# A change to a kernel

A Trainium2 kernel in raw Bass. Each change is traced through the code before it is run; then its result is given, and at the end why.

## The inputs

From the reference program:

~~~python
D_MODEL = 1024
BATCH = 1
SEQ = 512
DEPTH = 1
CHUNK = 64
Q_BLOCK = 128
EPS = 1e-6
H_A = 4
DH_A = 64
W_A = H_A * 2 * DH_A
H_B = 8
DH_B = 64
W_B = H_B * DH_B
H_I = 4
D_I = 64
TOPK_MAX = 256
N_MEM = 256
H_X = 4
DH_X = D_MODEL // H_X
N_GROUPS = 4
EXP_PER_GROUP = 8
N_EXPERTS = N_GROUPS * EXP_PER_GROUP
TOP_K_INNER = 2
D_EXPERT = 512
MOE_BLOCK = 256
IN_WIDTHS = (H_A * 2 * DH_A, H_A * 2 * DH_A, H_A * 2 * DH_A, H_B * DH_B, DH_B, DH_B, H_I * D_I, D_I, H_I)
D_IN = sum(IN_WIDTHS)
IN_SPLITS = tuple(sum(IN_WIDTHS[:i + 1]) for i in range(len(IN_WIDTHS) - 1))
kernel_name = "hybrid_diff_dsa_hiermoe_block"
_drawn_inputs = setup_inputs
def setup_inputs(seed: int = 0) -> dict:
    key = jax.random.key(seed)
    ks = jax.random.split(key, 32)
    def nrm(k, shape, scale):
        return jax.random.normal(k, shape, jnp.float32) * scale
    def gain(k, shape):
        return 1.0 + 0.02 * jax.random.normal(k, shape, jnp.float32)
    L, D = DEPTH, D_MODEL
    return {
        "x": nrm(ks[0], (BATCH, SEQ, D), 1.0),
        "mem": nrm(ks[1], (BATCH, N_MEM, D), 1.0),
        "mix_norm": gain(ks[2], (L, D)),
        "w_in": nrm(ks[3], (L, D, D_IN), D ** -0.5),
        "lam_q1": nrm(ks[4], (L, DH_A), 0.1),
        "lam_k1": nrm(ks[5], (L, DH_A), 0.1),
        "lam_q2": nrm(ks[6], (L, DH_A), 0.1),
        "lam_k2": nrm(ks[7], (L, DH_A), 0.1),
        "diff_subln": gain(ks[8], (L, 2 * DH_A)),
        "w_branch_a": nrm(ks[9], (L, W_A, D), W_A ** -0.5),
        "w_branch_b": nrm(ks[10], (L, W_B, D), W_B ** -0.5),
        "w_gate": nrm(ks[11], (L, D, 2 * D), D ** -0.5),
        "b_gate": nrm(ks[12], (L, 2 * D), 0.02),
        "w_out": nrm(ks[13], (L, D, D), D ** -0.5),
        "cross_norm": gain(ks[14], (L, D)),
        "mem_norm": gain(ks[15], (L, D)),
        "w_cq": nrm(ks[16], (L, D, D), D ** -0.5),
        "w_ckv": nrm(ks[17], (L, D, 2 * D), D ** -0.5),
        "w_co": nrm(ks[18], (L, D, D), D ** -0.5),
        "ffn_norm": gain(ks[19], (L, D)),
        "w_group": nrm(ks[20], (L, D, N_GROUPS), D ** -0.5),
        "b_group": nrm(ks[21], (L, N_GROUPS), 0.01),
        "w_router": nrm(ks[22], (L, D, N_EXPERTS), D ** -0.5),
        "b_router": nrm(ks[23], (L, N_EXPERTS), 0.01),
        "w1": nrm(ks[24], (L, N_EXPERTS, D, D_EXPERT), D ** -0.5),
        "w3": nrm(ks[25], (L, N_EXPERTS, D, D_EXPERT), D ** -0.5),
        "w2": nrm(ks[26], (L, N_EXPERTS, D_EXPERT, D), D_EXPERT ** -0.5),
        "final_norm": gain(ks[27], (D,)),
    }
def setup_inputs(seed=0):
    import zlib
    import numpy as np
    out = dict(_drawn_inputs(seed))
    spreads = {}
    factors = {'lam_q2': 2.759,
     'b_gate': 4.429,
     'cross_norm': 6.169,
     'mem_norm': 8.0,
     'b_group': 56.736,
     'b_router': 33.808,
     'final_norm': 9.706,
     'ffn_norm': 8.0}
    for name, (base, spread) in spreads.items():
        noise = np.random.default_rng([zlib.crc32(name.encode()), seed]).standard_normal(out[name].shape)
        drawn = base * np.exp(spread * noise) if base else spread * noise
        out[name] = __import__('jax').numpy.asarray(drawn.astype(out[name].dtype))
    for name, factor in factors.items():
        out[name] = (out[name] * factor).astype(out[name].dtype)
    return out
~~~

## The kernel

This version passes the check below. Parts that the changes do not touch are left out, as marked.

~~~python
import math
import concourse.bass as bass
from concourse import mybir
EPS = 1e-6
D = 1024
SEQ = 512
P = 128
KT = D // P
TT = SEQ // P
CHUNK = 64
H_A, DH_A = 4, 64
H_B, DH_B = 8, 64
# ... lines 13 to 17 left out
DH_X = D // H_X
# ... lines 19 to 35 left out
def build(nc, x, mem, mix_norm, w_in, lam_q1, lam_k1, lam_q2, lam_k2, diff_subln, w_branch_a, w_branch_b,
# ... lines 37 to 45 left out
    def at(name, shape, dtype, start, offset=0):
        return nc.alloc_sbuf_tensor_at(name, shape, dtype, offset=start + offset)
    KB = 1024
    R_RAW = region(48 * KB)
# ... lines 50 to 52 left out
    R_C = region(41 * KB)
    R_H = region(16 * KB)
# ... lines 55 to 77 left out
    vbwi = at("vbwi", [DH_B + H_I, SEQ], f32, R_B)
    qaT = at("qaT", [P, H_A, SEQ], f32, R_C)
    kaT = at("kaT", [P, H_A, SEQ], f32, R_C, 8 * KB)
    va = at("va", [P, TT, 512], f32, R_C, 16 * KB)
    qbT = at("qbT", [P, 4, SEQ], f32, R_C, 24 * KB)
    kbT = at("kbT", [P, SEQ], f32, R_C, 32 * KB)
    kiT = at("kiT", [P, SEQ], f32, R_C, 34 * KB)
    qiT = at("qiT", [P, 2, SEQ], f32, R_C, 36 * KB)
    vb = at("vb", [P, TT, DH_B], f32, R_C, 40 * KB)
# ... lines 87 to 93 stand in the diff
    mT_lo = at("mT_lo", [P, KT, N_MEM], f32r, R_C, 24 * KB)
    vc = at("vc", [P, MT, D], f32, R_C, 32 * KB)
    oT_hi = at("oT_hi", [P, KT, SEQ], f32r, R_C, 16 * KB)
    fT = at("fT", [P, KT, SEQ], f32, R_C, 16 * KB)
    gain_f = at("gain_f", [P, D], f32, R_C)
    gain_o = at("gain_o", [P, D], f32, R_C, 4 * KB)
    RT = 1988
    rt = at("rt", [P, RT], f32, R_C, 8 * KB)
    wr = at("wr", [P, KT, NG + NE], f32, R_C, 32 * KB)
    tri = at("tri", [P, P], bf16, R_C, 40 * KB)
    ones = at("ones", [P, P], bf16, R_C, 40 * KB + 256)
# ... lines 105 to 111 stand in the diff
    sg = at("sg", [P, DE], f32, R_C, 20 * KB)
    Hs = at("Hs", [P, DE], f32, R_C, 22 * KB)
    HT = at("HT", [P, 4, P], f32, R_C, 28 * KB)
    gg = at("gg", [P, DE], f32, R_C, 30 * KB)
    Yh = at("Yh", [P, D], f32r, R_C)
    Yl = at("Yl", [P, D], f32r, R_C, 32 * KB)
    S = at("S", [P, SEQ], f32r, R_C, 39 * KB)
# ... lines 119 to 146 left out
    sbuf = [[at(f"s{a}{m}", [P, SEQ], f32, R_RAW, (32, 36, 24)[a] * KB + 2 * KB * m) for m in (0, 1)]
            for a in range(3)]
    pT = [[at(f"pT{a}{m}", [P, TT, P], f32, R_RAW, (40, 28)[a] * KB + 2 * KB * m) for m in (0, 1)]
# ... lines 150 to 163 left out
    ident = small("ident", [P, P])
    cols = small("cols", [P, 49])
# ... lines 166 to 174 left out
    ssum = small("ssum", [P, 3, 4])
    rsum = small("rsum", [P, 3, 4])
# ... lines 177 to 245 left out
    CH_G = [fm_chunk(wg, 256 * j) for j in range(8)]
# ... lines 247 to 266 left out
    A_UNITS = [("A", qt, hd) for qt in range(TT) for hd in range(H_A)]
    B_UNITS = [("B", qt, pair) for qt in range(TT) for pair in range(H_B // 2)]
    UNITS = A_UNITS + B_UNITS
    steps = [("norm", "x"), ("cols",), ("split", 0)]
    steps += [("xT", k) for k in range(KT)] + [("split", 1), ("lambda",)]
    def fm(n, js=(0, 1)):
# ... lines 273 to 276 left out
    def tm(n, kind, between=()):
# ... lines 278 to 288 left out
    steps.append(("split", CH_VBWI + 2))
# ... lines 290 to 294 left out
    for n in CH_QA + CH_KA:
        for j in (0, 1):
            steps.append(("fm", n, j))
            if j == 1:
                steps.append(("split", n + 2))
            select(2 if selecting[0][0] == "index" else 3)
    steps += [("score", 0), ("score", 1)]
    tm(CH_VA, "va", between=selecting[:4])
# ... lines 303 to 305 left out
    for n in CH_QB:
        steps.append(("fm", n, 0))
        select(3)
        if n == CH_QB[1]:
            steps.append(("fin", 0))
        steps.append(("fm", n, 1))
        steps.append(("split", n + 2))
        select(3 if n == CH_QB[0] else 1)
    YA_NORM = len(A_UNITS) + 2
    gate_tiles = [(CH_G[g // 2], g % 2) for g in range(2 * KT)]
    for u in range(len(UNITS)):
        steps.append(("tr", u))
        if u + 1 < len(UNITS):
            steps.append(("fin", u + 1))
        if u + 3 < len(UNITS):
            _, qt, _ = UNITS[u + 3]
            assert not any(q <= qt for _, q, _ in selecting) or UNITS[u + 3][0] == "A"
            steps.append(("score", u + 3))
        if u + 2 < len(UNITS):
            steps.append(("exp", u + 2))
        if u % 4 == 0 and u:
            steps.append(("split", CH_G[u // 4 - 1] + 2))
        if u < 2 * len(gate_tiles):
            n, j = gate_tiles[u // 2]
            steps.append(("fm" if u % 2 else "fm_half", n, j))
        steps.append(("av", u))
        select(1)
        if u == YA_NORM:
# ... lines 334 to 340 stand in the diff
        steps.append(("split", n + 2))
    steps.append(("norm", "mem"))
    tm(CH_WO[0], "wo0")
    tm(CH_WO[1], "wo1", between=[("mT", k) for k in range(KT // 2)])
    steps += [("mT", k) for k in range(KT // 2, KT)]
    steps.append(("norm", "h1"))
    for n in CH_CK:
        fm(n)
    tm(CH_CV[0], "vc0")
    tm(CH_CV[1], "vc1")
    steps += [("cT", k) for k in range(KT)]
    fm(CH_CQ[0])
    steps.append(("cscore", 0))
    for hx in range(1, H_X):
        n = CH_CQ[hx]
        steps.append(("fm", n, 0))
        if hx >= 2:
            steps.append(("cav", hx - 2))
        steps += [("cfin", hx - 1), ("fm", n, 1), ("ctr", hx - 1), ("split", n + 2), ("cscore", hx)]
    steps += [("cav", H_X - 2), ("cfin", H_X - 1)]
    n = CH_CO[0]
    steps += [("tm", n, "co0", 0), ("ctr", H_X - 1), ("split", n + 2), ("cav", H_X - 1),
              ("tm", n, "co0", 1), ("tmout", n, "co0"), ("split", n + 3)]
# ... lines 364 to 366 left out
    steps = [s for s in steps if s[0] != "split" or s[1] < NCH]
    steps += [("norm", "h2"), ("rank",), ("x_at",)]
    use, fills = {}, [0]
    def fill(*key):
        use[key] = (fills[0] % 8, fills[0] // 8)
        fills[0] += 1
    for s in steps:
        kind = s[0]
        if kind == "fm_half":
            fill("fm", *s[1:])
        elif s in use:
            continue
        elif kind in ("cols", "xT", "mT", "cT", "fm", "vbwi", "vbwiT", "index", "yT", "rank", "x_at", "av"):
# ... lines 380 to 388 left out
        elif kind in ("score", "tr"):
            u = UNITS[s[1]]
            for m in range(1 if (kind, u[0]) == ("tr", "A") else 2):
                fill(kind, s[1], m)
        elif kind in ("merge", "cscore", "ctr", "cav"):
            for m in (0, 1):
                fill(*s, m)
    bank_uses = [max([n + 1 for b, n in use.values() if b == bank] or [0]) for bank in range(8)]
    sem = nc.alloc_semaphore
    bank_full = [sem(f"bank_full{b}") for b in range(8)]
    bank_free = [sem(f"bank_free{b}") for b in range(8)]
    raw_loaded = [sem(f"raw_loaded{s}") for s in range(RING)]
    e_loaded = [sem(f"e_loaded{s}") for s in range(NS)]
    w_hi, w_lo, half_used = sem("w_hi"), sem("w_lo"), sem("half_used")
    in_loaded, mem_loaded, h_loaded, gain_loaded = (sem(n) for n in ("in_loaded", "mem_loaded", "h_loaded", "gain_loaded"))
    x_loaded = [sem(f"x_loaded{t}") for t in range(TT)]
    const_done, keys_copied = sem("const_done"), sem("keys_copied")
    lam_sum, lam_exp = sem("lam_sum"), sem("lam_exp")
    router_scaled = sem("router_scaled")
    n_sum, n_mean, n_root, n_out = (sem(n) for n in ("norm_sum", "norm_mean", "norm_root", "norm_out"))
# ... lines 409 to 414 stand in the diff
    slots_done = sem("slots_done")
    dve_chain, act_chain, pool_chain = sem("dve_chain"), sem("act_chain"), sem("pool_chain")
    blk_loaded, xt_done, xt_kept, e_wused = sem("blk_loaded"), sem("xt_done"), sem("xt_kept"), sem("e_wused")
    sg_done, gg_done, h_done, turned, ht_kept = sem("sg_done"), sem("gg_done"), sem("h_done"), sem("turned"), sem("ht_kept")
    y_half, yh_kept, yl_kept, s_done = sem("y_half"), sem("yh_kept"), sem("yl_kept"), sem("s_done")
    comb_made, comb_added = sem("comb_made"), sem("comb_added")
    over_loaded, over_pe, over_act, over_dve = (sem(f"over_{n}") for n in ("loaded", "pe", "act", "dve"))
    xf_stored, x_tab, x_found = sem("xf_stored"), sem("x_tab"), sem("x_found")
    diag_made, rows_made, gate_tab, gates_found = sem("diag_made"), sem("rows_made"), sem("gate_tab"), sem("gates_found")
    rows_spread = sem("rows_spread")
    cleared = sem("cleared")
    over_seen, over_clear, over_tab, over_chain = sem("over_seen"), sem("over_clear"), sem("over_tab"), sem("over_chain")
    over_found, over_x, over_link = sem("over_found"), sem("over_x"), sem("over_link")
    over_read = sem("over_read")
    out_done = sem("out_done")
    NORMS, SUM_UPTO, OUT_UPTO, NORM_NO = {}, {}, {}, {}
    for name, tiles in (("x", TT), ("ya", 1), ("mem", MT), ("h1", TT), ("h2", TT), ("out", TT)):
        NORM_NO[name] = len(NORMS) + 1 + (TT - 1 if name == "out" else 0)
        NORMS[name] = tiles
        OUT_UPTO[name] = sum(NORMS.values())
# ... lines 435 to 441 stand in the diff
    halves = [s[1] for s in steps if s[0] == "tm" and s[3] == 0]
    def used_when(n):
        if n in halves:
            return half_used, halves.index(n) + 1
# ... lines 446 to 449 left out
        elif n == CH_K:
            key = ("fm", n, 0)
        elif n in CH_BR:
            key = ("merge", n, 1, 1)
        else:
            key = ("fm", n, 1)
        return bank_full[use[key][0]], use[key][1] + 1
# ... lines 457 to 517 left out
    with block:
        @block.sync
        def _(sp):
# ... lines 521 to 567 left out
            b, n = use["tm", CH_CO[1], TT - 1]
# ... lines 569 to 590 left out
        def _(pool):
# ... lines 592 to 596 left out
            link(pool.memset(ident[:, :], 0.0))
            link(pool.affine_select(out=ident[:, :], in_=ident[:, :], compare_op=ALU.not_equal, fill=1.0,
# ... lines 599 to 604 left out
                    places = row[:, BLK * half:BLK * half + BLK].rearrange("p (x m u) -> p x m u", m=8, u=4)
                    for odd, up, base in ((0, 1, 0), (1, -1, 15)):
                        pool.iota(places[:, :, :, odd::2], pattern=[[32 * rank, 2], [up * rank, 8], [16 * rank, 2]],
                                  base=base * rank + second * half, channel_multiplier=0, allow_small_or_imprecise_dtypes=True)
            for dst, pattern, base, up in ((pairs, [[2 * BLK, NQ]], 0, 0), (odd_e, [[0, NE // 2], [1, 2]], 0, 0), (p_col, [[0, 1]], 0, 1),
# ... lines 610 to 620 stand in the diff
            link(pool.affine_select(out=tri[:, :], in_=ones[:, :], compare_op=ALU.is_gt, fill=0.0,
                                    base=0, pattern=[[1, P]], channel_multiplier=-1))
            pool.iota(rt[:, 64:64 + NE], pattern=[[1, NE]], base=0, channel_multiplier=0,
                      allow_small_or_imprecise_dtypes=True).then_inc(const_done, 1)
            def take_pair(p):
# ... lines 626 to 653 left out
        def _(act):
            def tile_of(*key):
                b, n = use[key]
                act.wait_ge(bank_full[b], n + 1)
                return ps[b]
            def freed(*key):
                return bank_free[use[key][0]]
            def copied(*key):
                b, n = use[key]
                act.wait_ge(bank_free[b], n + 1)
# ... lines 664 to 686 left out
            for s in steps:
                kind = s[0]
                if kind == "cols":
                    p = tile_of(*s)
                    act.activation(cols[:, 0:40], p[:, 0:40], ACT.Copy)
                    act.activation(cols[:, 41:49], p[:, 41:49], ACT.Copy)
                    act.activation(cols[:, 40:41], p[:, 40:41], ACT.Copy, scale=1.0 - LAMBDA_INIT).then_inc(freed(*s), 1)
# ... lines 694 to 701 left out
                elif kind == "co":
                    t = s[1]
                    if t == 0:
                        act.activation(sqr[:, 15:16], ident[:, 0:1], ACT.Sqrt)
                    act.wait_ge(n_sum, SUM_UPTO["h1"] + t)
                    copied("tm", CH_CO[1], t)
# ... lines 708 to 714 left out
                elif kind == "split":
# ... lines 716 to 720 left out
                    act.activation(whi[n % 2][:, 0:w], raw[n % RING][:, 0:w], ACT.Copy).then_inc(w_hi, 1)
                elif kind in ("xT", "mT", "cT"):
                    k = s[1]
                    ncol = N_MEM if kind == "mT" else SEQ
                    dst, g0 = {"xT": (xT_hi, 0), "mT": (mT_hi, 16), "cT": (cT_hi, 8)}[kind]
                    p = tile_of(*s)
                    if s == ("xT", 0):
                        copied("cols")
# ... lines 729 to 740 stand in the diff
                                   tile_of(*s, 0)[:, :].rearrange("p (k n) -> p k n", n=P), ACT.Copy).then_inc(freed(*s, 0), 1)
                elif kind == "fm":
                    n, j = s[1:]
                    p = tile_of(*s)
                    if n == CH_K:
                        lower, upper = slice(0, 64), slice(64, P)
                        act.activation(kbT[lower, :], p[lower, :], ACT.Copy)
                        act.activation(kiT[upper, :], p[upper, :], ACT.Copy).then_inc(freed(*s), 1)
                        copied(*s)
                        act.dma_start(kiT[lower, :], kiT[upper, :]).then_inc(keys_copied, 16)
                        act.dma_start(kbT[upper, :], kbT[lower, :]).then_inc(keys_copied, 16)
                    elif n == CH_QI:
                        act.activation(qiT[:, j, :], p[:, :], ACT.Copy).then_inc(freed(*s), 1)
                    elif n in CH_QA:
                        act.activation(qaT[:, 2 * CH_QA.index(n) + j, :], p[:, :], ACT.Copy,
                                       scale=DH_A ** -0.5).then_inc(freed(*s), 1)
                    elif n in CH_KA:
                        act.activation(kaT[:, 2 * CH_KA.index(n) + j, :], p[:, :], ACT.Copy).then_inc(freed(*s), 1)
                    elif n in CH_QB:
                        act.activation(qbT[:, 2 * CH_QB.index(n) + j, :], p[:, :], ACT.Copy,
                                       scale=DH_B ** -0.5).then_inc(freed(*s), 1)
                    elif n in CH_G:
                        g = 2 * CH_G.index(n) + j
                        act.activation(gates[:, g, :], p[:, :], ACT.Identity,
                                       bias=cols[:, 24 + g:25 + g]).then_inc(freed(*s), 1)
                    elif n in CH_CK:
                        act.activation(kcT[:, 2 * CH_CK.index(n) + j, :], p[:, 0:N_MEM], ACT.Copy).then_inc(freed(*s), 1)
                    elif n in CH_CQ:
                        act.activation(qcT[:, 2 * CH_CQ.index(n) + j, :], p[:, :], ACT.Copy,
                                       scale=DH_X ** -0.5).then_inc(freed(*s), 1)
                elif kind == "vbwi":
                    act.activation(vbwi[:, :], tile_of(*s)[0:DH_B + H_I, :], ACT.Copy).then_inc(freed(*s), 1)
                elif kind == "vbwiT":
                    p = tile_of(*s)[:, 0:TT * 68].rearrange("p (t n) -> p t n", n=68)
                    act.activation(wi[:, :, :], p[:, :, 64:68], ACT.Copy, scale=H_I ** -0.5 * D_I ** -0.5)
                    act.activation(vb[:, :, :], p[:, :, 0:64], ACT.Copy).then_inc(freed(*s), 1)
                elif kind == "tmout" and s[2] in ("va", "vc0", "vc1"):
                    n, what = s[1:]
                    for t in range(MT if what != "va" else TT):
                        p = tile_of("tm", n, t)
                        dst = va[:, t, :] if what == "va" else vc[:, t, 512 * int(what[2]):512 * int(what[2]) + 512]
                        act.activation(dst, p[:, :], ACT.Copy).then_inc(freed("tm", n, t), 1)
                elif kind == "index":
                    qt, hd = s[1:]
                    q = (qt - 1) * H_I + hd
                    p = tile_of(*s)
                    if q >= 2:
                        act.wait_ge(index_added, q - 1)
                    act.activation(sbuf[1][q % 2][:, 0:kv(qt)], p[:, 0:kv(qt)], ACT.Relu).then_inc(freed(*s), 1)
                elif kind == "exp":
                    u = s[1]
                    _, qt, _ = UNITS[u]
                    for m in (0, 1):
                        act.wait_ge(max_done, 2 * u + m + 1)
# ... lines 795 to 800 stand in the diff
                    for m in range(1 if br == "A" else 2):
                        p = tile_of("tr", u, m)
                        if u >= 2:
                            tile_of("av", u - 2)
                        act.activation(pT[u % 2][m][:, 0:qt + 1, :], p[:, 0:kv(qt)].rearrange("p (s q) -> p s q", q=P),
                                       ACT.Copy).then_inc(freed("tr", u, m), 1)
                elif kind == "av":
                    u = s[1]
                    br, qt, j = UNITS[u]
                    if br == "A":
                        p = tile_of(*s)
                        act.activation(p[:, P:2 * P], p[:, 0:P], ACT.Square, scale=rsum[:, u % 3, 0:1],
# ... lines 813 to 818 stand in the diff
                    for g in (2 * s[1], KT + 2 * s[1]):
                        v = gates[:, g:g + 2, :].rearrange("p g n -> p (g n)")
                        act.activation(v, v, ACT.Sigmoid).then_inc(sig_done, 1)
                elif kind == "merge":
                    i = MERGES.index(s)
                    act.wait_ge(mg_sum, i + 1)
                    act.activation(mg_hi[:, i, :], gates[:, i, :], ACT.Copy).then_inc(mg_high, 1)
                elif kind == "cscore":
                    hx = s[1]
                    for m in (0, 1):
                        act.wait_ge(cmax_done, 2 * hx + m + 1)
                        for a in (0, 1):
                            qt = 2 * m + a
                            e = act.activation(cp[:, hx % 2, qt, :],
                                               ps[use[("cscore", hx, m)][0]][:, N_MEM * a:N_MEM * a + N_MEM],
                                               ACT.Exp, bias=nmax[:, hx % 2, qt:qt + 1],
                                               accum_out=ssum[:, hx % 2, qt:qt + 1])
                        e.then_inc(freed("cscore", hx, m), 1)
                elif kind == "ctr":
                    hx = s[1]
                    for m in range(MT):
                        p = tile_of("ctr", hx, m)
                        if hx >= 1:
                            tile_of("cav", hx - 1, 1)
                        act.activation(cpT[:, m, :], p[:, :], ACT.Copy).then_inc(freed("ctr", hx, m), 1)
                elif kind == "cav":
                    hx = s[1]
                    for m in (0, 1):
                        act.activation(oT_hi[:, 2 * hx + m, :], tile_of("cav", hx, m)[:, :], ACT.Copy).then_inc(act_hi, 1)
# ... lines 848 to 851 left out
            def rows_kept(p):
# ... lines 853 to 855 left out
                act.activation(XT[p % 2][:, 0:4, :], ps[0][:, :].rearrange("p (k n) -> p k n", n=P), ACT.Copy).then_inc(xt_kept, 1)
            def hidden(p):
# ... lines 858 to 860 left out
                act.activation(HT[:, :, :], ps[TURN_BANK[p]][:, :].rearrange("p (f n) -> p f n", n=P), ACT.Copy).then_inc(ht_kept, 1)
            def output(p):
                if p:
                    act.wait_ge(comb_made, NC * p)
                for n in (0, 1):
# ... lines 866 to 869 left out
                    act.activation(Yh[:, 512 * n:512 * n + 512], ps[4 + n][:, :], ACT.Copy).then_inc(yh_kept, 1)
            rows_kept(0)
            for p in range(NPAIR):
# ... lines 873 to 880 left out
                if p == 0:
                    act.wait_ge(slots_done, 1)
                    for k, bank in enumerate((3, 6)):
                        act.wait_ge(rows_made, k + 1)
                        act.activation(slot_row[:, k, :], ps[bank][:, :], ACT.Copy).then_inc(rows_spread, 1)
# ... lines 886 to 892 left out
            with act.If(n_over > 0):
                with act.Fori(NE, n_over + NE) as i:
# ... lines 895 to 901 left out
                    act.activation(Us_o[0:BLK, :], ps[2][0:BLK, :], ACT.Copy).then_inc(over_act, 1)
# ... lines 903 to 918 left out
        def _(dve):
# ... lines 920 to 924 left out
            def tile_of(*key):
                b, n = use[key]
                dve.wait_ge(bank_full[b], n + 1)
                return ps[b]
            def freed(*key):
                return bank_free[use[key][0]]
            def copied(*key):
                b, n = use[key]
                dve.wait_ge(bank_free[b], n + 1)
            def inverse_root(name, n, c, step=0):
# ... lines 935 to 939 left out
                link(dve.reciprocal(r, sqr[:, c]))
# ... lines 941 to 944 left out
            def norm(name):
                dve.wait_ge(n_sum, SUM_UPTO[name])
                inverse_root(name, D, slice(0, NORMS[name]))
# ... lines 948 to 956 left out
            def norm_of_tile(name, t):
                dve.wait_ge(n_sum, SUM_UPTO[name] - TT + t + 1)
                inverse_root(name, D, slice(t, t + 1), t)
                dve.scalar_tensor_tensor(h[:, t, :], h[:, t, :], rs[:, t:t + 1], gain_o[:, :],
                                         ALU.mult, ALU.mult).then_inc(n_out, 1)
            for s in steps:
# ... lines 963 to 965 left out
                elif kind == "lambda":
# ... lines 967 to 973 left out
                    link(dve.tensor_tensor(neglam[:, 2:3], neglam[:, 1:2], neglam[:, 0:1], ALU.subtract))
                    link(dve.tensor_scalar(neglam[:, 0:1], neglam[:, 2:3], -LAMBDA_INIT, None, ALU.add))
                elif kind == "split":
# ... lines 977 to 979 left out
                    dve.tensor_tensor(wlo[n % 2][:, 0:w], raw[n % RING][:, 0:w],
                                      whi[n % 2][:, 0:w].bitcast(f32), ALU.subtract).then_inc(w_lo, 1)
                elif kind in ("xT", "mT", "cT"):
                    k = s[1]
                    ncol = N_MEM if kind == "mT" else SEQ
                    lo, hi, g0 = {"xT": (xT_lo, xT_hi, 0), "mT": (mT_lo, mT_hi, 16), "cT": (cT_lo, cT_hi, 8)}[kind]
                    dve.wait_ge(act_hi, T_NO[s])
# ... lines 987 to 1000 stand in the diff
                    copied(*s)
                    r, w = sbuf[1][q % 2][:, 0:kv(qt)], work[qt][:, :]
                    if hd == 0:
                        dve.tensor_scalar(w, r, wi[:, qt, hd:hd + 1], None, ALU.mult).then_inc(index_added, 1)
# ... lines 1005 to 1007 left out
                    if hd == H_I - 1:
                        link(dve.memset(work[qt][0:CHUNK, kv(qt) - CHUNK:kv(qt)], -BIG))
                elif kind == "topk":
# ... lines 1011 to 1014 left out
                    if r == NROUND - 1:
                        link(dve.tensor_scalar(w, w, TAKEN / 3, BIG, ALU.is_gt, ALU.mult))
                        link(dve.tensor_tensor(w, w, dist[:, SEQ - kv(qt):SEQ], ALU.add))
                elif kind == "score":
                    u = s[1]
                    br, qt, j = UNITS[u]
                    for m in (0, 1):
                        if br == "A" or qt == 0:
                            d = dist[:, SEQ - kv(qt):SEQ]
                        else:
                            d = work[qt][:, :]
                        slope = 2.0 ** (-8.0 * (j + 1) / H_A) if br == "A" else 2.0 ** (-8.0 * (2 * j + m + 1) / H_B)
                        p = tile_of("score", u, m)
                        b = sbuf[u % 3][m][:, 0:kv(qt)]
                        if u >= 3 and m == 0:
                            tile_of("tr", u - 3, 0 if UNITS[u - 3][0] == "A" else 1)
                        dve.scalar_tensor_tensor(b, d, -slope, p[:, 0:kv(qt)], ALU.mult, ALU.add).then_inc(freed("score", u, m), 1)
                        copied("score", u, m)
                        dve.tensor_reduce(nmax[:, u % 3, m:m + 1], b, AX.X, ALU.max, negate=True).then_inc(max_done, 1)
                elif kind == "fin":
                    u = s[1]
                    br, qt, _ = UNITS[u]
                    dve.wait_ge(exp_done, 2 * u + 2)
                    if u >= 3:
                        copied("av", u - 3)
                    if br == "A":
                        link(dve.reciprocal(rsum[:, u % 3, 0:2], ssum[:, u % 3, 0:2]))
                        link(dve.tensor_scalar(rsum[:, u % 3, 2:3], rsum[:, u % 3, 1:2], neglam[:, 0:1],
                                               ssum[:, u % 3, 0:1], ALU.mult, ALU.mult))
# ... lines 1044 to 1059 stand in the diff
                    y = ya[:, :, :].rearrange("p t (j n) -> p (t j) n", n=P)
                    dve.tensor_tensor(y, y, rs[:, 0:16].unsqueeze(2).to_broadcast([P, 16, P]), ALU.mult).then_inc(n_out, 1)
                elif kind == "merge":
                    i = MERGES.index(s)
                    dve.wait_ge(sig_done, 2 * (i // 2) + 2)
                    g0, g1 = gates[:, i, :], gates[:, KT + i, :]
                    dve.tensor_tensor(g0, tile_of(*s, 0)[:, :], g0, ALU.mult).then_inc(freed(*s, 0), 1)
                    dve.tensor_tensor(g1, tile_of(*s, 1)[:, :], g1, ALU.mult).then_inc(freed(*s, 1), 1)
                    copied(*s, 0)
                    copied(*s, 1)
                    dve.tensor_tensor(g0, g0, g1, ALU.add).then_inc(mg_sum, 1)
                    dve.wait_ge(mg_high, i + 1)
                    dve.tensor_tensor(mg_lo[:, i, :], g0, mg_hi[:, i, :].bitcast(f32), ALU.subtract).then_inc(mg_low, 1)
                elif kind == "co":
                    t = s[1]
                    v = h[:, t, 512:1024]
                    dve.tensor_tensor(v, tile_of("tm", CH_CO[1], t)[:, :], v, ALU.add).then_inc(freed("tm", CH_CO[1], t), 1)
                    if t == 0:
                        dve.wait_ge(gain_loaded, 16 * 6)
                        dve.tensor_tensor(wr[:, :, :], wr[:, :, :],
                                          cols[:, 41:49].unsqueeze(2).to_broadcast([P, KT, NG + NE]),
# ... lines 1081 to 1086 left out
                elif kind == "fT":
                    t = s[1]
                    dve.tensor_copy(fT[:, 4:8, P * t:P * t + P],
                                    tile_of(*s, 1)[:, :].rearrange("p (k n) -> p k n", n=P)).then_inc(freed(*s, 1), 1)
                elif kind == "hn":
                    t = s[1]
                    dve.wait_ge(n_sum, SUM_UPTO["h2"] - TT + t + 1)
                    inverse_root("h2", D, slice(t, t + 1), t)
# ... lines 1095 to 1098 left out
                elif kind == "tmout" and s[2][:2] in ("wo", "co"):
                    n, what = s[1:]
                    half = int(what[2])
                    if what == "wo0":
                        dve.wait_ge(h_loaded, 16)
                    for t in range(TT):
                        v = h[:, t, 512 * half:512 * half + 512]
                        dve.tensor_tensor(v, tile_of("tm", n, t)[:, :], v, ALU.add).then_inc(freed("tm", n, t), 1)
# ... lines 1107 to 1119 left out
                elif kind == "cav":
                    hx = s[1]
                    for m in (0, 1):
                        dve.wait_ge(act_hi, len(T_NO) + 2 * hx + m + 1)
                        dve.tensor_tensor(oT_lo[:, 2 * hx + m, :], tile_of("cav", hx, m)[:, :],
                                          oT_hi[:, 2 * hx + m, :].bitcast(f32), ALU.subtract).then_inc(freed("cav", hx, m), 1)
            wide = [P, TT, NG + NE]
            p = tile_of("logits")[:, 0:TT * (NG + NE)].rearrange("p (t n) -> p t n", t=TT)
            dve.tensor_tensor(r_log, p, rs[:, 0:TT].unsqueeze(2).to_broadcast(wide), ALU.mult).then_inc(freed("logits"), 1)
# ... lines 1129 to 1140 left out
            dve.tensor_tensor(r_gdif, gl, r_gmax.unsqueeze(2).to_broadcast([P, TT, NG]), ALU.subtract).then_inc(route_in, 1)
# ... lines 1142 to 1149 left out
            dve.tensor_tensor(r_d2, r_m2, r_m1, ALU.subtract).then_inc(route_in, 1)
# ... lines 1151 to 1177 left out
            dve.tensor_scalar(x_at[:, :], tile_of("x_at")[:, 0:NE // 2], float(NONE_AT), None, ALU.add).then_inc(x_found, 1)
            p = tile_of("rank")[:, 0:(TT + 1) * NE].rearrange("p (t e) -> p t e", e=NE)
            dve.tensor_copy(r_rank, p).then_inc(freed("rank"), 1)
# ... lines 1181 to 1199 left out
            dve.tensor_tensor(diag[:, :, :], ident[:, :].unsqueeze(1).to_broadcast(wide),
                              slot_f[:, :].unsqueeze(2).to_broadcast(wide), ALU.mult).then_inc(diag_made, 1)
# ... lines 1202 to 1227 left out
            def rest(p):
                for n in (0, 1):
                    dve.wait_ge(yh_kept, 2 * p + n + 1)
                    c = slice(512 * n, 512 * n + 512)
                    dve.tensor_tensor(Yl[:, c], ps[4 + n][:, :], Yh[:, c].bitcast(f32), ALU.subtract).then_inc(yl_kept, 1)
# ... lines 1233 to 1332 left out
        def _(pe):
            def opened(*key):
                b, n = use[key]
                if n:
                    pe.wait_ge(bank_free[b], n)
# ... lines 1338 to 1340 left out
            def copied(*key):
                b, n = use[key]
                pe.wait_ge(bank_free[b], n + 1)
# ... lines 1344 to 1356 left out
            for s in steps:
                kind = s[0]
                if kind == "cols":
                    pe.wait_ge(in_loaded, 16 * 10)
                    pe.wait_ge(const_done, 1)
                    pe.transpose(opened(*s)[:, 0:49], crows[:, :], ident[0:49, 0:49]).then_inc(full(*s), 1)
                elif kind == "fT":
                    t = s[1]
                    copied("tm", CH_CO[1], t)
                    for half in (0, 1):
                        o = opened(*s, half)
                        for k in range(4):
                            kk = 4 * half + k
                            ins = pe.transpose(o[:, P * k:P * k + P], h[:, t, P * kk:P * kk + P], ident[:, :])
                        ins.then_inc(full(*s, half), 1)
                elif kind == "co":
# ... lines 1373 to 1376 left out
                    for k in range(4):
                        a = slice(P * t, P * t + P)
                        ins = product(ps[use["tm", n, t][0]][:, :], oT_hi[:, 4 + k, a], oT_lo[:, 4 + k, a],
                                      bhi[:, k, :], blo[:, k, :], False, k == 3)
                    ins.then_inc(full("tm", n, t), 1)
                elif kind in ("xT", "mT", "cT"):
                    name, src = {"xT": ("x", xrow), "mT": ("mem", mrow), "cT": ("h1", hn)}[kind]
                    k = s[1]
                    if k == 0:
                        pe.wait_ge(n_out, OUT_UPTO[name])
                    o = opened(*s)
                    for t in range(NORMS[name]):
# ... lines 1389 to 1402 stand in the diff
                    halved = ("fm_half", n, j) in steps
                    if n in CH_CK:
                        bhi, blo, ncol, src = mT_hi, mT_lo, N_MEM, "mT"
                    elif n in CH_CQ:
                        bhi, blo, ncol, src = cT_hi, cT_lo, SEQ, "cT"
                    else:
                        bhi, blo, ncol, src = xT_hi, xT_lo, SEQ, "xT"
# ... lines 1410 to 1414 left out
                    o = (ps[use["fm", n, j][0]] if halved and kind == "fm" else opened("fm", n, j))[:, 0:ncol]
                    ahi, alo = wview(n)
                    c = slice(P * j, P * j + P)
                    for k in ks:
                        if j == 0 and n in (CH_K, CH_CK[0], CH_CQ[0]):
                            copied(src, k)
                        ins = product(o, ahi[:, k, c], alo[:, k, c], bhi[:, k, :], blo[:, k, :], k == 0, k == KT - 1)
                    if kind == "fm":
                        ins.then_inc(full(*s), 1)
                elif kind == "vbwi":
# ... lines 1425 to 1427 left out
                    for k in range(KT):
                        ins = product(o[0:DH_B + H_I, :], ahi[:, k, :], alo[:, k, :], xT_hi[:, k, :], xT_lo[:, k, :],
                                      k == 0, k == KT - 1)
                    ins.then_inc(full(*s), 1)
                elif kind == "vbwiT":
                    copied("vbwi")
                    o = opened(*s)
                    for t in range(TT):
                        ins = pe.transpose(o[:, 68 * t:68 * t + 68], vbwi[:, P * t:P * t + P],
                                           ident[0:DH_B + H_I, 0:DH_B + H_I])
                    ins.then_inc(full(*s), 1)
                elif kind == "tm":
                    _, n, what, half = s
                    pe.wait_ge(w_lo, n + half + 1)
                    ahi, alo = {"va": (xT_hi, xT_lo), "wo": (mg_hi, mg_lo), "vc": (mT_hi, mT_lo),
# ... lines 1443 to 1445 left out
                    if what == "co0":
                        for hx in (2 * half, 2 * half + 1):
                            for m in (0, 1):
                                copied("cav", hx, m)
                    bhi, blo = wview(n + half)
                    for t in range(MT if what[:2] == "vc" else TT):
                        o = opened("tm", n, t) if half == 0 else ps[use[("tm", n, t)][0]]
                        a = slice(P * t, P * t + P)
# ... lines 1454 to 1461 left out
                elif kind == "index":
                    qt, hd = s[1:]
                    if (qt, hd) == (1, 0):
                        pe.wait_ge(keys_copied, 32)
                        for j in (0, 1):
                            copied("fm", CH_QI, j)
                        copied("vbwiT")
                    a = slice(64 * (hd % 2), 64 * (hd % 2) + 64)
                    pe.matmul(opened(*s)[:, 0:kv(qt)], qiT[a, hd // 2, P * qt:P * qt + P], kiT[a, 0:kv(qt)],
                              start=True, stop=True).then_inc(full(*s), 1)
                elif kind == "score":
                    u = s[1]
                    br, qt, j = UNITS[u]
                    if (qt, j) == (0, 0):
                        for n in CH_QA + CH_KA if br == "A" else CH_QB:
                            for jj in (0, 1):
                                copied("fm", n, jj)
                    for m in (0, 1):
                        a = slice(64 * m, 64 * m + 64)
                        q = (qaT if br == "A" else qbT)[a, j, P * qt:P * qt + P]
                        k = kaT[a, j, 0:kv(qt)] if br == "A" else kbT[a, 0:kv(qt)]
                        pe.matmul(opened("score", u, m)[:, 0:kv(qt)], q, k, start=True, stop=True).then_inc(full("score", u, m), 1)
                elif kind == "tr":
                    u = s[1]
                    br, qt, _ = UNITS[u]
                    pe.wait_ge(fin_done, u + 1)
                    for m in range(1 if br == "A" else 2):
                        o = opened("tr", u, m)
                        for k in range(qt + 1):
                            ins = pe.transpose(o[:, P * k:P * k + P], sbuf[u % 3][m][:, P * k:P * k + P], ident[:, :])
                        ins.then_inc(full("tr", u, m), 1)
                elif kind == "av":
                    u = s[1]
                    br, qt, j = UNITS[u]
                    if u == 0:
                        for t in range(TT):
                            copied("tm", CH_VA, t)
# ... lines 1499 to 1517 stand in the diff
                        o = opened(*s, m)[:, :]
                        for k in range(4):
                            ins = product(o, ahi[:, 4 * m + k, c], alo[:, 4 * m + k, c], bhi[:, k, :], blo[:, k, :],
                                          k == 0, k == 3)
                        ins.then_inc(full(*s, m), 1)
                elif kind == "cscore":
                    hx = s[1]
                    for n in (CH_CK if hx == 0 else []) + [CH_CQ[hx]]:
                        for j in (0, 1):
                            copied("fm", n, j)
# ... lines 1528 to 1535 left out
                elif kind == "ctr":
                    hx = s[1]
                    pe.wait_ge(cfin_done, hx + 1)
                    for m in range(MT):
                        o = opened("ctr", hx, m)
                        for qt in range(TT):
                            ins = pe.transpose(o[:, P * qt:P * qt + P], cp[:, hx % 2, qt, P * m:P * m + P], ident[:, :])
                        ins.then_inc(full("ctr", hx, m), 1)
                elif kind == "cav":
                    hx = s[1]
                    if hx == 0:
                        for n, _ in (CH_CV[0], 0), (CH_CV[1], 0):
                            for t in range(MT):
                                copied("tm", n, t)
                    for m in range(MT):
                        copied("ctr", hx, m)
# ... lines 1552 to 1557 left out
                elif kind == "logits":
# ... lines 1559 to 1561 left out
                    o = opened("logits") if t == 0 else ps[use[("logits",)][0]]
# ... lines 1563 to 1578 left out
                elif kind == "x_at":
                    o = opened(*s)
                    pe.wait_ge(x_tab, 1)
                    pair_table(o[:, 0:NE // 2], one_lane, slice(0, P), (by_p, by_tile)).then_inc(full(*s), 1)
# ... lines 1583 to 1638 left out
            def body(p):
# ... lines 1640 to 1648 left out
                else:
# ... lines 1650 to 1653 left out
                    pe.matmul(ps[4][:, NE // 2:NE // 2 + 1], lane[:, :], ident[:, 0:1], start=True, stop=True).then_inc(gates_found, 1)
# ... lines 1655 to 1671 left out
            for b in range(8):
                if bank_uses[b] and b != use["x_at",][0]:
                    pe.wait_ge(bank_free[b], bank_uses[b])
# ... lines 1675 to 1745 left out
~~~

## The check

Each version is built for the chip and then run in the instruction-level simulator with its race detector on. The run must end, and the outputs must be finite and agree with the reference within bounds. A version can fail by a data race, a semaphore race, a deadlock, NaN or inf, wrong values, a read of memory that it has not written, or a refusal by the build. The simulator fills memory that was never written with NaN and refuses most reads of bytes that still belong to an earlier tile. The race detector takes semaphore waits and drains, with what follows from them, as order. Queue order serves between TensorE's matmuls and transposes, except in the row-tile case below; on another engine it does not order a compute instruction's write after an earlier compute instruction's read, whatever the distance. It also counts as data races, when nothing orders them, two engines on one PSUM bank and 32-partition quadrant, reads included; two matmuls from different row tiles of one tiling mode into one bank and quadrant; and two Pool instructions in which different Q7 cores both read or both write the same 16 partitions, the cores being counted from each operand's start partition. A wait on an engine's compute instruction covers its earlier compute instructions. Most reads of SBUF or PSUM bytes last written under another tensor's name are refused, padding included.

## Change 1, to the kernel above

~~~diff
--- before.py
+++ after.py
@@ -87,7 +87,7 @@
     yaT_hi = at("yaT_hi", [P, 4, SEQ], f32r, R_C)
     yaT_lo = at("yaT_lo", [P, 4, SEQ], f32r, R_C, 8 * KB)
     ybT_hi = at("ybT_hi", [P, 4, SEQ], f32r, R_C, 16 * KB)
-    ybT_lo = at("ybT_lo", [P, 4, SEQ], f32r, R_C, 24 * KB)
+    ybT_lo = at("ybT_lo", [P, 4, SEQ], f32r, R_H, 8 * KB)
     mrow = at("mrow", [P, MT, D], f32, R_C)
     kcT = at("kcT", [P, KT, N_MEM], f32, R_C, 8 * KB)
     mT_hi = at("mT_hi", [P, KT, N_MEM], f32r, R_C, 16 * KB)
@@ -105,7 +105,6 @@
     M_bf = at("M_bf", [P, TT, NE], bf16, R_C, 40 * KB + 512)
     xrow = at("xrow", [P, TT, D], f32, R_H)
     ya = at("ya", [P, TT, 512], f32, R_H)
-    yb = at("yb", [P, TT, 512], f32, R_H, 8 * KB)
     h = at("h", [P, TT, D], f32, R_H)
     blk = at("blk", [P, D], f32, R_C, 16 * KB)
     XT = [at(f"XT{b}", [P, KT, P], f32, R_C, (24, 8)[b] * KB) for b in (0, 1)]
@@ -334,7 +333,7 @@
             steps.append(("yanorm",))
         if YA_NORM + 2 <= u < YA_NORM + 6:
             steps.append(("yT", "a", u - YA_NORM - 2))
-    steps += [("yT", "b", j) for j in range(4)] + [("split", CH_G[-1] + 2)] + [("sigmoid", i) for i in range(KT // 2)]
+    steps += [("split", CH_G[-1] + 2)] + [("sigmoid", i) for i in range(KT // 2)]
     for n in CH_BR:
         for j in (0, 1):
             steps.append(("merge", n, j))
@@ -409,6 +408,7 @@
     act_hi = sem("act_hi")
     index_added = sem("index_added")
     max_done, exp_done, fin_done = sem("max_done"), sem("exp_done"), sem("fin_done")
+    sum_inverted = sem("sum_inverted")
     sig_done, mg_sum, mg_high, mg_low = sem("sig_done"), sem("mg_sum"), sem("mg_high"), sem("mg_low")
     cmax_done, cfin_done = sem("cmax_done"), sem("cfin_done")
     onehots, route_in, route_exp = sem("onehots"), sem("route_in"), sem("route_exp")
@@ -435,7 +435,7 @@
         SUM_UPTO[name] = sum(n for a, n in NORMS.items() if a != "ya")
     T_NO = {}
     for s in steps:
-        if s[0] in ("xT", "yT", "mT", "cT"):
+        if s[0] in ("xT", "yT", "mT", "cT") or s[0] == "av" and UNITS[s[1]][0] == "B":
             T_NO[s] = len(T_NO) + 1
     def kv(qt):
         return P * (qt + 1)
@@ -610,11 +610,9 @@
                                            (tile_col, [[0, TOPK], [P, TT]], -NONE_AT, 0),
                                            (blocks_o, [[1, 2], [2, NOQ]], 0, 0)):
                 pool.iota(dst[:, :], pattern=pattern, base=base, channel_multiplier=up, allow_small_or_imprecise_dtypes=True)
-            b, n = use[("yT", "b", 3)]
-            pool.wait_ge(bank_free[b], n + 1)
-            pool.dma_start(h[:, :, :], x[0].rearrange("(t p) n -> p t n", p=P)).then_inc(h_loaded, 16)
             pool.wait_ge(mg_low, len(MERGES))
             pool.dma_start(mrow[:, :, :], mem[0].rearrange("(t p) n -> p t n", p=P)).then_inc(mem_loaded, 16)
+            pool.dma_start(h[:, :, :], x[0].rearrange("(t p) n -> p t n", p=P)).then_inc(h_loaded, 16)
             b, n = use[LAST_CAV]
             pool.wait_ge(bank_full[b], n + 1)
             link(pool.memset(ones[:, :], 1.0))
@@ -729,12 +727,8 @@
                     act.activation(dst[:, k, :], p[:, 0:ncol], ACT.Copy,
                                    scale=cols[:, g0 + k:g0 + k + 1]).then_inc(act_hi, 1)
                 elif kind == "yT":
-                    br, j = s[1:]
-                    p = tile_of(*s)
-                    if br == "a":
-                        act.activation(yaT_hi[:, j, :], p[:, :], ACT.Copy, scale=cols[:, 40:41]).then_inc(act_hi, 1)
-                    else:
-                        act.activation(ybT_hi[:, j, :], p[:, :], ACT.Copy).then_inc(act_hi, 1)
+                    j = s[2]
+                    act.activation(yaT_hi[:, j, :], tile_of(*s)[:, :], ACT.Copy, scale=cols[:, 40:41]).then_inc(act_hi, 1)
                 elif kind == "fT":
                     t = s[1]
                     act.activation(fT[:, 0:4, P * t:P * t + P],
@@ -795,6 +789,14 @@
                         b = sbuf[u % 3][m][:, 0:kv(qt)]
                         act.activation(b, b, ACT.Exp, bias=nmax[:, u % 3, m:m + 1],
                                        accum_out=ssum[:, u % 3, m:m + 1]).then_inc(exp_done, 1)
+                elif kind == "fin" and UNITS[s[1]][0] == "B":
+                    u = s[1]
+                    qt = UNITS[u][1]
+                    act.wait_ge(sum_inverted, u - len(A_UNITS) + 1)
+                    for m in (0, 1):
+                        b = sbuf[u % 3][m][:, 0:kv(qt)]
+                        ins = act.activation(b, b, ACT.Copy, scale=rsum[:, u % 3, m:m + 1])
+                    ins.then_inc(fin_done, 1)
                 elif kind == "tr":
                     u = s[1]
                     br, qt, _ = UNITS[u]
@@ -813,6 +815,8 @@
                                        accum_out=ss[:, H_A * qt + j:H_A * qt + j + 1])
                         act.activation(ya[:, qt, P * j:P * j + P], tile_of(*s)[:, 0:P], ACT.Copy,
                                        scale=rsum[:, u % 3, 0:1]).then_inc(freed(*s), 1)
+                    else:
+                        act.activation(ybT_hi[:, j, P * qt:P * qt + P], tile_of(*s)[:, 0:P], ACT.Copy).then_inc(act_hi, 1)
                 elif kind == "yanorm":
                     root("ya", 16)
                 elif kind == "sigmoid":
@@ -987,14 +991,10 @@
                     dve.scalar_tensor_tensor(lo[:, k, :], tile_of(*s)[:, 0:ncol], cols[:, g0 + k:g0 + k + 1],
                                              hi[:, k, :].bitcast(f32), ALU.mult, ALU.subtract).then_inc(freed(*s), 1)
                 elif kind == "yT":
-                    br, j = s[1:]
+                    j = s[2]
                     dve.wait_ge(act_hi, T_NO[s])
-                    if br == "a":
-                        dve.scalar_tensor_tensor(yaT_lo[:, j, :], tile_of(*s)[:, :], cols[:, 40:41],
-                                                 yaT_hi[:, j, :].bitcast(f32), ALU.mult, ALU.subtract).then_inc(freed(*s), 1)
-                    else:
-                        dve.tensor_tensor(ybT_lo[:, j, :], tile_of(*s)[:, :], ybT_hi[:, j, :].bitcast(f32),
-                                          ALU.subtract).then_inc(freed(*s), 1)
+                    dve.scalar_tensor_tensor(yaT_lo[:, j, :], tile_of(*s)[:, :], cols[:, 40:41],
+                                             yaT_hi[:, j, :].bitcast(f32), ALU.mult, ALU.subtract).then_inc(freed(*s), 1)
                 elif kind == "index":
                     qt, hd = s[1:]
                     q = (qt - 1) * H_I + hd
@@ -1044,16 +1044,15 @@
                         p0, p1 = (sbuf[u % 3][m][:, 0:kv(qt)] for m in (0, 1))
                         dve.scalar_tensor_tensor(p0, p1, rsum[:, u % 3, 2:3], p0, ALU.mult, ALU.add).then_inc(fin_done, 1)
                     else:
-                        dve.reciprocal(rsum[:, u % 3, 0:2], ssum[:, u % 3, 0:2]).then_inc(fin_done, 1)
-                        dve.wait_ge(fin_done, u + 1)
+                        dve.reciprocal(rsum[:, u % 3, 0:2], ssum[:, u % 3, 0:2]).then_inc(sum_inverted, 1)
                 elif kind == "av":
                     u = s[1]
                     br, qt, j = UNITS[u]
                     if br == "B":
-                        p = tile_of(*s)[:, 0:2 * DH_B].rearrange("p (m n) -> p m n", m=2)
-                        dve.tensor_tensor(yb[:, qt, P * j:P * j + P].rearrange("p (m n) -> p m n", m=2), p,
-                                          rsum[:, u % 3, 0:2].unsqueeze(2).to_broadcast([P, 2, DH_B]),
-                                          ALU.mult).then_inc(freed(*s), 1)
+                        c = slice(P * qt, P * qt + P)
+                        dve.wait_ge(act_hi, T_NO[s])
+                        dve.tensor_tensor(ybT_lo[:, j, c], tile_of(*s)[:, 0:P], ybT_hi[:, j, c].bitcast(f32),
+                                          ALU.subtract).then_inc(freed(*s), 1)
                 elif kind == "yanorm":
                     copied("av", len(A_UNITS) - 1)
                     inverse_root("ya", 2 * DH_A, slice(0, 16))
@@ -1389,14 +1388,12 @@
                         ins = pe.transpose(o[:, P * t:P * t + P], src[:, t, P * k:P * k + P], ident[:, :])
                     ins.then_inc(full(*s), 1)
                 elif kind == "yT":
-                    br, j = s[1:]
-                    if s == ("yT", "b", 0):
-                        copied("av", len(UNITS) - 1)
+                    j = s[2]
                     if s == ("yT", "a", 0):
                         pe.wait_ge(n_out, OUT_UPTO["ya"])
                     o = opened(*s)
                     for t in range(TT):
-                        ins = pe.transpose(o[:, P * t:P * t + P], (ya if br == "a" else yb)[:, t, P * j:P * j + P], ident[:, :])
+                        ins = pe.transpose(o[:, P * t:P * t + P], ya[:, t, P * j:P * j + P], ident[:, :])
                     ins.then_inc(full(*s), 1)
                 elif kind in ("fm", "fm_half"):
                     n, j = s[1:]
@@ -1499,19 +1496,23 @@
                     o = opened(*s)
                     for m in range(1 if br == "A" else 2):
                         copied("tr", u, m)
-                        for k in range(qt + 1):
-                            v = va[:, k, P * j:P * j + P] if br == "A" else vb[:, k, :]
-                            ins = pe.matmul(o[:, DH_B * m:DH_B * m + (P if br == "A" else DH_B)], pT[u % 2][m][:, k, :], v,
+                    for k in range(qt + 1):
+                        if br == "A":
+                            ins = pe.matmul(o[:, 0:P], pT[u % 2][0][:, k, :], va[:, k, P * j:P * j + P],
                                             start=(k == 0), stop=(k == qt))
+                        else:
+                            for m in (0, 1):
+                                ins = pe.matmul(o[DH_B * m:DH_B * m + DH_B, 0:P], vb[:, k, :], pT[u % 2][m][:, k, :],
+                                                start=(k == 0), stop=(k == qt))
                     ins.then_inc(full(*s), 1)
                 elif kind == "merge":
                     _, n, j = s
                     if j == 0:
                         pe.wait_ge(w_lo, n + 1)
                     if n == CH_BR[0] and j == 0:
-                        for br in "ba":
-                            for jj in range(4):
-                                copied("yT", br, jj)
+                        for jj in range(4):
+                            copied("yT", "a", jj)
+                        copied("av", len(UNITS) - 1)
                     ahi, alo = wview(n)
                     c = slice(P * j, P * j + P)
                     for m, (bhi, blo) in enumerate(((yaT_hi, yaT_lo), (ybT_hi, ybT_lo))):
~~~

### Trace

1. Hunks in order:
   - `ybT_lo` moves from R_C+24 KB to R_H+8 KB, and `yb` (R_H+8 KB) goes.
   - The four `("yT","b",j)` steps go, so four bank fills go.
   - `sum_inverted` is new. `T_NO` counts B `av` steps.
   - Pool loads `h` after `mg_low` and `mrow`.
   - ACT drops the b case of `yT`, gains a B `fin` (scales `sbuf` by `rsum`, increments `fin_done`) and a B `av` (writes `ybT_hi`).
   - DVE drops the b case of `yT`. Its B `fin` signals `sum_inverted`, and its B `av` writes `ybT_lo`.
   - PE drops the b transposes, its B `av` writes a transposed product, and the merge waits on `av` 31.

2. `ybT_lo`: 4·512·4 = 8 KB fills R_H 8–16 KB. Earlier tenant: `xrow`, read by the `xT` transposes. The first write, DVE `av` 16, follows `dve.wait_ge(act_hi, T_NO[s])`, whose ACT increment waited for PE's `av` 16, later than every `xT`. Later tenant: `h`. Pool now waits `mg_low` ≥ `len(MERGES)`; the last increment follows the last merge products, which read `ybT_lo`. `ya` in the lower half was read by PE before those merges. The later load is needed and is placed correctly. `wo0` on DVE still waits `h_loaded` 16, and neither that load nor its wait depends on anything after `wo0`, so no cycle arises.

3. `ybT_hi` occupies R_C 16–24 KB, the bytes of `va`, and is now written while units run. Can it destroy `va`? `va` is read only by A units 0–15. ACT's first write, at u = 16, waits `tile_of(*s)` for `av` 16. Matmuls complete in program order, as the Trainium skill's TensorE page states, so `av` 15's read is finished. Old `ybT_lo` bytes at 24 KB hold `qbT`, live through unit 31's score; the move away avoids exactly that overwrite.

4. Removed fills shift later banks by four. All `opened`, `full`, `freed` follow `use`, so the shift is consistent there. Could `x_at` land on a hard-coded bank used early, such as `ps[4]`? The final loop skips `use["x_at",][0]` but waits on the rank bank. On DVE, `x_at` is read by the `x_found` instruction and then `r_rank` is copied with `freed("rank")`; waiting for that bank's last free covers the `x_at` read too. Whatever bank results, the loop orders its reuse. Lines 1583–1638 are left out and settle nothing more.

5. `T_NO`: ACT's `act_hi` increments must occur in step order. In a loop trip the steps are `av` u, then `yT a`; trip 20 gives `av` 20 then `("yT","a",0)`. With 8 `xT` first: `av` 16 is 9, `av` 20 is 13, `yT a 0` is 14, `yT a 3` is 20, `av` 24 is 21, `av` 31 is 28. ACT walks the same list with one increment each. `cav` waits `len(T_NO) + 2*hx + m + 1`, and the total, 28 + 8 `mT` + 8 `cT` = 44, precedes every `cav`. Counts agree.

6. `fin_done` now has two incrementers. DVE supplies 1–16 (A), ACT 17–32 (B). Can ACT's first arrive before DVE's sixteenth and meet PE's wait for 16? ACT waits `sum_inverted` ≥ 1, raised by DVE's reciprocal of unit 16, after DVE's unit 15 instruction; a wait covers earlier ones. DVE adds nothing to it after unit 15. So each value has one possible source. `sum_inverted` has one source: unit 16 gives 1, unit 31 gives 16, matching `u - len(A_UNITS) + 1`.

7. ACT B `fin`: reads `sbuf`, which ACT's own exp wrote. Is same-engine order needed? DVE's reciprocal followed `exp_done` ≥ 2u+2, so waiting on it covers both exps as well as `rsum`. Both m buffers are written in place, and the increment is on the second, covering the first. PE's `tr` waits `fin_done` ≥ u+1. The next writer of that slot, DVE `score` u+3, waits for the `tr` bank full, which PE reached after that wait.
   `rsum[u%3]`: DVE `fin` u+3 waits `copied("av", u)`; for B that free is DVE's own `av` instruction after `act_hi`, which follows ACT's `fin` read. At the border, `fin` 16 rewrites slot 1 after `av` 13 (A), freed by ACT after its read. `ssum` slot u: exp u+3 waits `max_done` of score u+3, later on DVE than the reciprocal of u. Removing `dve.wait_ge(fin_done, u + 1)` loses nothing, since DVE no longer reads B `rsum`.

8. Deadlock around trip u = 20: ACT order is `tr` 20, `fin` 21, exp 22, `av` 20. DVE order is `fin` 21, `score` 23, `av` 20. ACT `fin` 21 needs DVE `fin` 21, which needs exp 21 (ACT, trip 19) and `av` 18 (trip 18). PE `tr` 20 needs ACT `fin` 20, from trip 19. DVE `av` 20 needs ACT `av` 20, which needs PE `av` 20, ACT `tr` 20 and earlier. ACT exp 22 needs `score` 22, trip 19 on DVE. The banks of `score` 23 were last held eight fills back, by `tr` 19 or `av` 18, released earlier. No cycle. The last trip, u = 31, has no `fin`, `score` or exp.

9. PE B `av`: stationary `vb[:, k, :]` is [128 keys, 64], moving `pT` [128 keys, 128 queries], so the output is 64 partitions × 128 fp32 at partition 0 or 64. Shapes agree, and 64 is a legal column-tile start. All contractions use 128 rows, so there is one row tile. The groups m = 0 and m = 1 are interleaved: at qt = 1, start m0, start m1, add m0, add m1. Does the second start clear the first's bits? The Trainium skill's PSUM page limits the cleared region to the written quadrants: 0–1 against 2–3, independent. `full` is on the final matmul, m = 1 at k = qt. `vb` was ordered by `copied("vbwiT")` at the index step, and both `pT` by the `copied("tr", u, m)` loop.

10. Values: partition 64m+d of tile j is feature 128j+64m+d, what the removed transpose gave, and columns `P*qt` are the queries. Probabilities are divided per query partition before the transpose, in slot m, so the missing later division is made up. hi is rounded to f32r, and lo is PSUM minus hi. Units cover all 4 j × 4 qt, so both tensors are complete.

11. Bank access at B `av`: ACT reads, DVE reads only after that `act_hi`, and DVE frees once. DVE has one PSUM and one SBUF input. ACT Copy with a per-partition scale is legal.

12. Merge: `copied("av", 31)` covers all earlier DVE lo writes and, through `act_hi`, all ACT hi writes. `yT a` is still waited for. `mT_hi` later overwrites `ybT_hi` behind PE work after the merges.

13. No fault is found. The riskiest new access is the shared `fin_done` increment from ACT, closed by `act.wait_ge(sum_inverted, u - len(A_UNITS) + 1)`; next is `ybT_lo` under `h`, closed by the `mg_low` wait. The forecast is a pass, with left-out lines the remaining doubt.

Verdict before the run: it passes the check (chance of passing: 87 in 100).

### Result

The version failed with a data race.

~~~text
RaceCondition: Single-core race (core 0)
READ(gates_72) without proper synchronization with prior op WRITE(gates_72) which is Activation instruction #290, but this READ is only synchronized with Activation instructions through #289.
Prior Instruction I-1386 : ACT Activation wait:S[bank_full1]>=26 out=[dt.float32@gates_72_set+7680:[[8192, 128], [1, 512]]] in=[dt.float32@ps1_set:[[512, 128], [1, 512]], dt.float32@cols_171_set+39:[[49, 128], [1, 1]], 1, 0] func=ActivationFunctionType.Identity  update:S[bank_free1]++1
Current Instruction I-1399 : ACT Activation out=[dt.float32@gates_72_set+7168:[[8192, 128], [1, 1024]]] in=[dt.float32@gates_72_set+7168:[[8192, 128], [1, 1024]], 0, 1, 0] func=ActivationFunctionType.Sigmoid  update:S[sig_done]++1
~~~

## Trying a fix

The message names ACT against itself. Instruction #290 (I-1386) writes `gates` at element 7680 = 15·512, so it is the `CH_G` copy of tile g = 15, which increments `bank_free1`. I-1399 is the Sigmoid over 7168, tiles 14 and 15, the second one of `("sigmoid", 3)`. Tile 15 is copied at u = 31, just before `av` 31. The sigmoid branch has no wait, and ACT's wait for `av` 31 does not cover the copy, because PE's `av` 31 does not depend on it. The removed `("yT", "b", j)` steps stood between; their bank waits likely carried the order. ACT must wait for its own gate copies. A wait in the sigmoid branch states that directly for every tile pair, without restoring the transposes. The j = 1 copy covers the earlier j = 0 copy.

~~~diff
--- before.py
+++ after.py
@@ -822,4 +822,5 @@
                 elif kind == "sigmoid":
                     for g in (2 * s[1], KT + 2 * s[1]):
+                        copied("fm", CH_G[g // 2], 1)
                         v = gates[:, g:g + 2, :].rearrange("p g n -> p (g n)")
                         act.activation(v, v, ACT.Sigmoid).then_inc(sig_done, 1)
~~~

For `("sigmoid", 3)` the pairs start at g = 6 and 14, so the second wait names `CH_G[7]`, j = 1, whose count on `bank_free1` is raised by I-1386 itself. All awaited copies precede the sigmoids in ACT's stream, so no deadlock arises. Later frees of a bank follow PE's `opened` wait on the same count, so no semaphore race arises. The remaining risk is another order that the removed steps supplied, or a fault in left-out lines. Chance of passing: 83 in 100.

The patched version passed the check.

The pass confirms that ACT's wait for its own gate copies cures the fault, though the patched version was not run on a chip. It does not test the eight waits apart: only the pair from g = 14 was reported, and the other seven likely repeat an order that ACT already had. Change 1 stays whole; given up is starting the last Sigmoid while tile 15's copy is unfinished. No other printed place needs mending.

## Why change 1 failed

The check's rule decides it: an ACT read after an ACT write of the same bytes needs a semaphore wait or a drain, directly or through what follows from one; queue order is not enough.

Before the change, the removed steps gave that wait. The fill for the last gate tile happens at `fm_half`, u = 30. The eight fills after it were `av` 30, two for `tr` 31, `av` 31 and `yT b` 0–3, so `yT b` 3 took the same bank. PE's `opened` waited there for ACT's gate increment, and ACT's `tile_of` then waited for PE.

On a chip it is unclear. Seven other sigmoid activations separate the pair. The Trainium skill's VectorE page reports stale same-engine reads between consecutive instructions on VectorE, and one ScalarE accumulator case, but nothing at this distance on ScalarE.

The trace in hindsight. Step 4 went wrong. It closed the removed fills with "All `opened`, `full`, `freed` follow `use`, so the shift is consistent there", checking bank numbering but not which order the removed bank reuse had supplied to other readers.

No step visited `act.activation(v, v, ACT.Sigmoid)`, although the diff's edited `steps +=` line places the sigmoids directly after the loop, apart from a split.

Step 7 asked "Is same-engine order needed?" for `sbuf` and found a wait; the same question on `gates` finds none for g = 15. Step 13's pass therefore rested on an incomplete list. The recounts of `T_NO` in step 5 (28, then 44) and of the banks in step 8 hold.

To carry over. When a change removes steps that fill PSUM banks, count eight fills back from each removed one and check whether its bank waits were the only order between two accesses to the same bytes of which at least one is a write, on two engines or on one whose queue order does not serve; here these are ACT's gate write and its sigmoid.
